# A change to a kernel

A Trainium2 kernel in raw Bass. Each change is traced through the code before it is run; then its result is given, and at the end why.

## The inputs

From the reference program:

~~~python
D_MODEL = 2048
BATCH = 1
SEQ = 128
DEPTH = 1
DEC_BATCH = 1
DEC_SEQ = 512
PAST_LEN = 128
GRID_W = 64
N_MOD = 6
EPS = 1e-6
DN_HEADS = 8
DN_DK = 128
DN_DV = 128
DN_CHUNK = 64
CONV_K = 3
QK_W = DN_HEADS * DN_DK
V_W = DN_HEADS * DN_DV
GM_GROUPS = 8
GM_CH = 128
GM_WIDTH = GM_GROUPS * GM_CH
GM_CHUNK = 128
N_IN = 2 * QK_W + 2 * V_W + 4 * DN_HEADS + 2 * GM_WIDTH + 2 * D_MODEL
PEER_HEADS = 8
PEER_NKEYS = 128
PEER_EXPERTS = PEER_NKEYS * PEER_NKEYS
PEER_DKEY = 256
PEER_TOPK = 16
PEER_TOKEN_BLOCK = 128
kernel_name = "hybrid_deltanet_gmlp_peer_diffusion_step"
_drawn_inputs = setup_inputs
def setup_inputs(seed: int = 0) -> dict:
    key = jax.random.key(seed)
    ks = jax.random.split(key, 32)
    f32 = jnp.float32
    L, D = DEPTH, D_MODEL
    nrm = lambda k, shape, scale: jax.random.normal(k, shape, f32) * scale
    dt = jnp.exp(jax.random.uniform(ks[11], (L, 2, DN_HEADS), f32, np.log(1e-3), np.log(1e-1)))
    return {
        'x_prompt': nrm(ks[0], (BATCH, SEQ, D), 1.0),
        'x_sample': nrm(ks[1], (DEC_BATCH, DEC_SEQ, D), 1.0),
        'state_delta': nrm(ks[2], (DEC_BATCH, DEPTH, 2, DN_HEADS, DN_DK, DN_DV), DN_DK ** -0.5),
        'c': nrm(ks[3], (DEC_BATCH, D), 1.0),
        'c_ctx': nrm(ks[4], (D,), 1.0),
        'w_mod': nrm(ks[5], (L, D, N_MOD * D), D ** -0.5),
        'b_mod': nrm(ks[6], (L, N_MOD * D), 0.02),
        'norm_mix': 1.0 + nrm(ks[7], (L, D), 0.02),
        'w_in': nrm(ks[8], (L, D, N_IN), D ** -0.5),
        'conv_w': nrm(ks[9], (L, CONV_K, 2 * QK_W + V_W), CONV_K ** -0.5),
        'dn_a_log': jnp.log(jax.random.uniform(ks[10], (L, 2, DN_HEADS), f32, 1.0, 16.0)),
        'dn_dt_bias': dt + jnp.log(-jnp.expm1(-dt)),
        'dn_norm': 1.0 + nrm(ks[12], (L, DN_DV), 0.02),
        'gm_norm': 1.0 + nrm(ks[13], (L, GM_WIDTH), 0.02),
        'gm_w_s': nrm(ks[14], (L, GM_GROUPS, GM_CHUNK, GM_CHUNK), GM_CHUNK ** -0.5),
        'gm_b_s': 1.0 + nrm(ks[15], (L, GM_GROUPS, GM_CHUNK), 0.02),
        'w_branch_a': nrm(ks[16], (L, V_W, D), V_W ** -0.5),
        'w_branch_b': nrm(ks[17], (L, GM_WIDTH, D), GM_WIDTH ** -0.5),
        'w_out': nrm(ks[18], (L, D, D), D ** -0.5),
        'norm_ffn': 1.0 + nrm(ks[19], (L, D), 0.02),
        'peer_w_query': nrm(ks[20], (L, D, PEER_HEADS, PEER_DKEY), D ** -0.5),
        'peer_sub_keys': nrm(ks[21], (L, PEER_HEADS, 2, PEER_NKEYS, PEER_DKEY // 2), (PEER_DKEY // 2) ** -0.5),
        'peer_u': nrm(ks[22], (L, PEER_EXPERTS, D), D ** -0.5),
        'peer_v': nrm(ks[23], (L, PEER_EXPERTS, D), PEER_HEADS ** -0.5),
        'norm_final': 1.0 + nrm(ks[24], (D,), 0.02),
    }
def setup_inputs(seed=0):
    import zlib
    import numpy as np
    out = dict(_drawn_inputs(seed))
    spreads = {}
    factors = {'dn_norm': 22.505,
     'gm_norm': 20.016,
     'gm_b_s': 22.832,
     'norm_ffn': 10.89,
     'norm_final': 8.146}
    for name, (base, spread) in spreads.items():
        noise = np.random.default_rng([zlib.crc32(name.encode()), seed]).standard_normal(out[name].shape)
        drawn = base * np.exp(spread * noise) if base else spread * noise
        out[name] = __import__('jax').numpy.asarray(drawn.astype(out[name].dtype))
    for name, factor in factors.items():
        out[name] = (out[name] * factor).astype(out[name].dtype)
    return out
~~~

## The kernel

This version passes the check below. Parts that the changes do not touch are left out, as marked.

~~~python
import math
from contextlib import ExitStack
import numpy as np
import concourse.bass as bass
from concourse import mybir
from concourse.alu_op_type import AluOpType as ALU
ACT = mybir.ActivationFunctionType
AX_X = mybir.AxisListType.X
F32 = mybir.dt.float32
I32 = mybir.dt.int32
U32 = mybir.dt.uint32
P = 128
# ... lines 13 to 24 left out
TILE = 2048
# ... lines 26 to 35 left out
DENSE = 224
SPARE = 2 * P - DENSE
PARTS = P // SPARE
HALF = 64
TOKENS = 8
GROUPS = DENSE // TOKENS
# ... lines 42 to 62 left out
RING, E, HL, C, DD, BG, ARENA = 0, 8192, 12288, 20480, 32768, 41216, 50176
def allocate(nc, ctx):
# ... lines 65 to 89 left out
    t.ring = t.m[:, RING:RING + 4 * TILE].rearrange("p (s n) -> p s n", s=4)
# ... lines 91 to 93 left out
    def sem(name):
        t.own.append(nc.alloc_semaphore(name, t.cleared.pop(0) if t.cleared else None))
# ... lines 96 to 115 left out
    for g, first, nb in ((c, 0, 1), (l, 1, 4), (p, 1, 1), (r, 2, 3)):
        g.cond, g.first, g.nb, g.nt, g.ctx = min(first, 1), first, nb, nb * P, first == 0
        g.d = lambda o, n: at(DD + o, n)
        g.vg = at(C + H * g.nt, H * g.nt)
        g.on, g.gm = (at(C + i * H * g.nt, H * g.nt).rearrange("p (h n) -> p h n", h=H) for i in (0, 2))
    for g in (c, l):
        g.heads = at(C, 3 * H * g.nt).rearrange("p (w n) -> p w n", n=g.nt)
        g.o_all = at(DD, g.nb * HD).rearrange("p (b h n) -> p b h n", b=g.nb, h=H)
    c.h, l.h = tiled(C + 8192, P), tiled(HL, LAT)
# ... lines 125 to 127 left out
    c.x, p.x, r.x = blocks(at(C + 3072, D), 1), blocks(at(DD + 2048, D), 1), blocks(at(HL, 3 * D), 3)
    c.part, p.part, r.part = at(DD + 6144, COL), at(C + 4096, COL), at(C, 3 * COL)
    c.junk, p.junk, r.junk = at(DD + 6656, COL), at(C + 4608, COL), at(C + 1536, COL)
    c.gt1, p.gt1, r.gt1 = at(C + 5120, D), at(DD + 4096, D), at(C + 4096, D)
    c.norm2, p.norm2, r.norm2 = at(DD + 4096, D), at(C + 5120, D), at(C + 2048, D)
    c.h2, p.h2, r.h2 = blocks(at(BG + 6144, D), 1), blocks(at(C + 6144, D), 1), blocks(at(C, 3 * D), 3)
    c.h2t, p.h2t, r.h2t = tiled(DD, P), tiled(DD + 4096, P), tiled(DD, 3 * P)
    for g, routed, temp in ((c, BG + 8192, C + 8192), (p, BG + 8576, C + 4096), (r, BG + 6144, HL + 3488)):
# ... lines 136 to 140 left out
        g.search = C + 8192 if g is r else E
    c.more, l.more = C + 3072, BG
    c.index, c.weight, c.dots = (at(BG + 8192 + i * P, P) for i in range(3))
    l.index, l.weight, l.dots = (at(BG + i * 4 * P, 4 * P) for i in range(3))
    c.best, c.key0, c.key1 = (at(C + 8192 + i * P, P) for i in range(3))
    l.best, l.key0, l.key1 = (at(BG + 1536 + i * 4 * P, 4 * P) for i in range(3))
    c.scratch, l.scratch = at(C + 8576, 1184), at(BG + 3072, 4736)
    for g in (c, l):
        g.index = g.index.bitcast(I32)
    t.slot = [at(o, D) for o in (BG, BG + D, BG + 2 * D, DD + 6400, E + D, E, HL + D, HL + 2 * D, HL + 3 * D,
                                    C + 10240, BG + 6144)]
    t.mod_slot = [at(BG + s * TILE, TILE) for s in range(3)]
    m = C + 10240
# ... lines 154 to 162 left out
    for total, index, weight, dots, picks in (
# ... lines 164 to 169 left out
        t.segments.append(seg)
# ... lines 171 to 177 left out
def tile_slot(t, n):
    return t.ring[:, (t.tiles + n) % 4, :]
def tile_done(e, t, n):
    e.wait_ge(t.tile_done, t.tiles + n + 1)
def load_tile(e, t, src, n, tile):
    g = t.tiles + n
    after(e, t.tile_done, g - 3)
    e.dma_start(t.ring[:, g % 4, 0:src.shape[2]], src[tile]).then_inc(t.full[g % 4], 16)
# ... lines 186 to 229 left out
def take(t, counts, slots, base=0, extra=()):
    t.ids = [*range(base, base + slots), *extra]
    out, t.slots, t.held = [], len(t.ids), t.rows
    for n in counts:
        n = min(n, ROWS - t.rows)
        out.append(range(t.rows, t.rows + n))
# ... lines 236 to 263 left out
def gather_ahead(pool, nc, t, a, slots=(0, 1, 2)):
    for i, s in enumerate(slots):
# ... lines 266 to 289 left out
def use_rows(dve, nc, t, rows):
    for e in rows:
        slot, full, landed = t.place[e]
        dve.wait_ge(full, landed)
        if turns(t, e):
            weigh(dve, nc, t, e)
        use_row(dve, nc, t, e, slot)
# ... lines 297 to 302 left out
def modulation(nc, t, a):
    groups = M_FIRST
    tiles = 4 * groups
    x = [t.m[:, DD:DD + D]] + [t.m[:, C + i * D:C + (i + 1) * D] for i in range(NB - 1)]
# ... lines 307 to 408 left out
def mixer_input(nc, t, a):
    c, l = t.group[:2]
    x = [t.m[:, DD:DD + D]] + [t.m[:, C + i * D:C + (i + 1) * D] for i in range(NB - 1)]
# ... lines 412 to 438 left out
def qkv(nc, t, a, g, block):
# ... lines 440 to 453 left out
    behind = take(t, [0] * tiles if ctx else [2] + [4, 5] * 10 + [4, 2, 0], 6)
# ... lines 455 to 530 left out
    def _(dve):
# ... lines 532 to 552 left out
        for n in range(tiles):
# ... lines 554 to 559 left out
            use_rows(dve, nc, t, behind[n])
# ... lines 561 to 629 left out
def deltanet(nc, t, a, g, block):
# ... lines 631 to 647 left out
    behind = take(t, [4] * loads, 3, 6)
# ... lines 649 to 696 left out
    def _(pool):
# ... lines 698 to 708 left out
        def state(n, r, j, b):
# ... lines 710 to 715 left out
            elif j == 0:
# ... lines 717 to 728 left out
        for n, at in enumerate(order):
# ... lines 730 to 744 left out
    def _(pe):
# ... lines 746 to 814 left out
        for n, at in enumerate(order):
# ... lines 816 to 830 left out
    def _(dve):
# ... lines 832 to 880 left out
        for n, at in enumerate(order):
            r, j, b = at
            for k in range(1, LEVELS):
# ... lines 884 to 887 left out
                elif k == 2:
                    nc.vector.tensor_tensor(kd, banks(6), wide(tail, P), ALU.mult)
                elif k == 3:
# ... lines 891 to 893 left out
                elif n + 1 < 2 * nb and k == 4:
                    differences(n + 1, *order[n + 1])
                elif n + 1 < 2 * nb and k == 5:
                    strict(n + 1, *order[n + 1])
                if n < loads and k in (1, 2, 3, 5):
                    use_rows(dve, nc, t, behind[n][k * 3 // 4:k * 3 // 4 + 1])
# ... lines 900 to 912 left out
    def _(act):
# ... lines 914 to 916 left out
        def exponents(n):
            for u in range(2):
                for i, (ap, scale) in enumerate(((m_, -1.0), (qk[n % 2], 1.0))):
# ... lines 920 to 949 left out
def branches(nc, t, a, g, block):
# ... lines 951 to 965 left out
    behind = take(t, [0] * (2 * H + 1) if ctx else [5, 4] * (H // 2) + [34] + [5] * (H - 2) + [4, 0], 4)
# ... lines 967 to 981 left out
    def _(pool):
# ... lines 983 to 986 left out
        for n in range(H):
# ... lines 988 to 992 left out
            elif n:
# ... lines 994 to 1059 left out
    def _(dve):
# ... lines 1061 to 1073 left out
        for n in range(H):
# ... lines 1075 to 1081 left out
            use_rows(dve, nc, t, z_behind[n])
        use_rows(dve, nc, t, vg_behind)
# ... lines 1084 to 1101 left out
        for n in range(H):
# ... lines 1103 to 1109 left out
            use_rows(dve, nc, t, u_behind[n])
# ... lines 1111 to 1147 left out
def merge(nc, t, a, g, block):
# ... lines 1149 to 1153 left out
    behind = take(t, [0] * KD if ctx else [2] * 5 + [1] * 9 + [0, 0] if nb == 1 else [10] * (KD - 2) + [4, 0], 5)
# ... lines 1155 to 1160 left out
    def _(sp):
        for n in range(1, KD):
            for s, name in enumerate(("w_ga", "w_a", "w_gb", "w_b")):
# ... lines 1164 to 1180 left out
    def _(pe):
        if joined:
            pe.wait_ge(t.u_read, H)
        for n in range(KD):
            for s, (x, chunks) in enumerate(((h, KD), (on, H), (h, KD), (gm, H))):
# ... lines 1186 to 1223 left out
    def _(dve):
        if joined:
            dve.wait_ge(t.mix_read, H)
        for n in range(KD):
# ... lines 1228 to 1236 left out
            use_rows(dve, nc, t, behind[n])
# ... lines 1238 to 1243 left out
def merge_one(nc, t, a, g, block):
# ... lines 1245 to 1247 left out
    behind = take(t, [0] * 16 if ctx else [2] * 5 + [1] * 9 + [0, 0], 5)
# ... lines 1249 to 1276 left out
    def _(pe):
# ... lines 1278 to 1286 left out
        for c in range(4):
            for s, (x, tiles) in enumerate(((h, 4), (g.on, 2), (h, 4), (g.gm, 2))):
# ... lines 1289 to 1337 left out
    def _(dve):
        if not ctx:
            dve.wait_ge(t.mix_read, H)
        for c in range(4):
            for u, dst in ((0, row_part), (1, other)):
# ... lines 1343 to 1349 left out
                if not u:
                    use_rows(dve, nc, t, behind[4 * c])
                    use_rows(dve, nc, t, behind[4 * c + 1])
            dve.wait_ge(part_done, 2 * c + 2)
            nc.vector.tensor_tensor(row_part, row_part, other, ALU.add).then_inc(sum_done, 1)
            use_rows(dve, nc, t, behind[4 * c + 2])
            use_rows(dve, nc, t, behind[4 * c + 3])
# ... lines 1357 to 1361 left out
def output_projection(nc, t, a, g, block):
# ... lines 1363 to 1369 left out
    behind = take(t, [4, 4, 4, 4, 4, 4, 3, 3, 2, 0, 0, 0] if last else [0] * (4 * nb), 4)
    if last:
        x_c, gt_c, norm_c = (t.m[:, o:o + D] for o in (C + 8192, C + 10240, HL + 6144))
# ... lines 1373 to 1386 left out
    def _(act):
        if ctx:
            act.wait_ge(t.merged_done, 4)
        elif last:
# ... lines 1391 to 1440 left out
    def _(dve):
# ... lines 1442 to 1456 left out
        elif last:
            dve.wait_ge(t.ahead, t.loaded)
        for c in range(4):
            for b in range(nb):
# ... lines 1461 to 1467 left out
                use_rows(dve, nc, t, behind[nb * c + b])
# ... lines 1469 to 1476 left out
    def _(pool):
        if last:
            pool.wait_ge(x2_in, 16 * nb)
        elif ctx:
# ... lines 1481 to 1491 left out
def expert_input(nc, t, a, g, block):
    nb, x, h2, h2t = g.nb, g.x, g.h2, g.h2t
# ... lines 1494 to 1498 left out
    def _(act):
# ... lines 1500 to 1503 left out
        for b in range(nb):
            for k in range(4):
                act.wait_ge(turned, 4 * b + k + 1)
                nc.scalar.activation(h2t[:, 4 * k:4 * k + 4, b * P:(b + 1) * P],
# ... lines 1508 to 1538 left out
def scores(nc, t, a, g, block):
    nb, nt, ctx, h2t = g.nb, g.nt, g.ctx, g.h2t
# ... lines 1541 to 1564 left out
    if spread:
        shared = lambda o, n: t.m[:, C + o:C + o + n]
# ... lines 1567 to 1573 left out
    behind = take(t, [10, 3, 3, 2, 3, 3, 3, 2, 0] if nb == 3 else [0 if ctx else 4] + [0] * H, 4 if nb == 3 else 3)
    @block.sync
    def _(sp):
# ... lines 1577 to 1583 left out
        elif nb == 1:
            for n, name in enumerate(("w_ga", "w_a", "w_gb", "w_b")):
# ... lines 1586 to 1623 left out
    def _(pe):
# ... lines 1625 to 1634 left out
        for n in range(tiles):
            after(pe, query_done, n - 3)
            tile_full(pe, t, n)
            project(pe, t.ps[:, n % 4, 0:nt], tile_slot(t, n), h2t).then_inc(t.tile_done, 1)
# ... lines 1639 to 1675 left out
    def _(dve):
# ... lines 1677 to 1728 left out
                dve.wait_ge(spread_step, 5 * (h - 1) + 5)
            at, by16, by4 = (place_f[:, u * n5:(u + 1) * n5] for u in range(3))
            first, second = spot_f[:, 0:n5], spot_f[:, n5:2 * n5]
            step.step(nc.vector.scalar_tensor_tensor(out=first, in0=by4, scalar=float(FULL - FULL * TOPK // FEW),
                                                     in1=by16, op0=ALU.add, op1=ALU.max))
            for out, w in ((down[0], TOPK), (down[1], FEW)):
                ins = nc.vector.scalar_tensor_tensor(out=out, in0=first, scalar=-float(w), in1=at, op0=ALU.mult,
                                                     op1=ALU.add)
            step.step(ins)
            ins = nc.vector.scalar_tensor_tensor(out=second, in0=down[1], scalar=float(FULL * FEW - FULL * TOPK),
                                                 in1=down[0], op0=ALU.add, op1=ALU.max)
            if h < spread:
                ins.then_inc(spot_done, 1)
            else:
                step.step(ins)
            if h < spread:
                return
            spots = far[1] if spread else onehot
            ins = nc.vector.tensor_tensor(spots.rearrange("p (m j) -> p m j", j=TOPK),
                                          spot_f.unsqueeze(2).to_broadcast([P, 2 * n5, TOPK]),
                                          t.iota.unsqueeze(1).to_broadcast([P, 2 * n5, TOPK]), ALU.is_equal)
            step.step(ins)
            for u in range(2):
                four = spots[:, u * nb * 256:(u + 1) * nb * 256].rearrange("p (b k j) -> p b k j", b=nb, k=TOPK)
                ins = nc.vector.tensor_tensor(
                    four, four, keyf[h % 2][u].unsqueeze(2).to_broadcast([P, nb, TOPK, TOPK]), ALU.mult)
            step.step(ins)
            for u in range(2):
                ins = nc.vector.tensor_reduce(
                    key[u][:, :, h, :],
                    spots[:, u * nb * 256:(u + 1) * nb * 256].rearrange("p (b k j) -> p b k j", b=nb, k=TOPK),
                    AX_X, ALU.add)
            step.step(ins)
        def nearest(h):
            dve.wait_ge(near_done, h + 1)
            for u in range(2):
                ins = nc.vector.tensor_reduce(
                    key[u][:, :, h, :],
                    far[h % 2][:, u * nb * 256:(u + 1) * nb * 256].rearrange("p (b k j) -> p b k j", b=nb, k=TOPK),
                    AX_X, ALU.min)
            ins.then_inc(keys_done, 1)
        dve.wait_ge(t.x_spilled, 16 * (NB - 1 + g.first + nb))
        use_rows(dve, nc, t, behind[0])
        for h in range(H):
            top(2 * h)
            top(2 * h + 1)
            route(h)
            if 0 < h < spread + 1 and h < H - 1:
                nearest(h - 1)
            use_rows(dve, nc, t, behind[h + 1])
            if ctx and h % 2 == 1 and h < H - 1:
                mod_finish(dve, nc, t, (m0 + 2 * h + 2) // 4 - 1)
        if ctx:
            mod_finish(dve, nc, t, M_REST - 1)
        if spread:
            nearest(H - 2)
        flat = g.best.rearrange("p (m k) -> p m k", k=TOPK)
        step.step(nc.vector.tensor_copy(total, flat[:, :, 0]))
        nc.vector.tensor_tensor(flat, flat, wide(total, TOPK), ALU.subtract).then_inc(exp_done, 1)
        nc.vector.scalar_tensor_tensor(out=g.index, in0=g.key0, scalar=float(NKEYS), in1=g.key1,
                                       op0=ALU.mult, op1=ALU.add).then_inc(index_done, 1)
        dve.wait_ge(exp_done, 2)
        step.step(nc.vector.tensor_reduce(total, flat, AX_X, ALU.add))
        step.step(nc.vector.reciprocal(total, total))
        nc.vector.tensor_tensor(g.weight.rearrange("p (m k) -> p m k", k=TOPK), flat, wide(total, TOPK),
                                ALU.mult).then_inc(index_done, 1)
        dve.wait_ge(index_done, 2)
    t.tiles += tiles
def experts(nc, t, a, block):
    r = t.group[3]
    lead, spare, last = t.segments[1:]
    base = t.tiles
    ring = [t.ring[:, (base + i) % 4, :] for i in range(4)]
    full = [t.sem(f"ex_full{i}") for i in range(3)]
    (tile, act_done, keys_ps, keys_kept, hot_done, gate_ps, gated, bank_done, kept_done, spare_in, spare_ps, spare_kept,
     aux_in, consts_in, fin_step, fin_root, y_done, folded, turned, joined, squared, norm_step, dense_out) = (
        t.sem("ex_" + n) for n in (
            "tile", "act_done", "keys_ps", "keys_kept", "hot_done", "gate_ps", "gated", "bank_done", "kept_done",
            "spare_in", "spare_ps", "spare_kept", "aux_in", "consts_in", "fin_step", "fin_root", "y_done",
            "folded", "turned", "joined", "squared", "norm_step", "dense_out"))
# ... lines 1809 to 1815 stand in the diff
    kept = t.m[:, C + 8192:C + 8192 + KD * DENSE].rearrange("p (c n) -> p c n", n=DENSE)
    fresh = [t.m[:, C + 11776 + i * DENSE:C + 11776 + (i + 1) * DENSE] for i in range(2)]
    turned_keys = t.m[:, BG + 7296:BG + 7296 + 3 * DENSE].rearrange("p (i n) -> p i n", n=DENSE)
    key0, key1, weight = (turned_keys[:, i] for i in range(3))
    junk = t.m[:, BG + 7296:BG + 7296 + COL]
    gt, norm = t.m[:, DD:DD + D], t.m[:, DD + D:DD + 2 * D]
    x = [t.m[:, DD + 2 * D:DD + 3 * D], ring[3], t.m[:, DD + 2 * D:DD + 3 * D], lead.total, spare.total]
    finals = ((lead, P), (spare, SPARE), (last, P))
    rows_of = ((1, 0, P), (3, P - SPARE, SPARE), (4, 0, P), (2, 0, P), (3, 0, P - SPARE))
    dense = ((x[3], P), (x[4], P - SPARE))
# ... lines 1826 to 1834 stand in the diff
    bank_of = ((0, 1, 2, 3, 4, 5, 6, 7) * 2, (2, 3, 4, 5, 6, 7, 0, 1, 2, 3, 4, 5, 2, 3, 4, 5))
    turn_banks = ((6, 7), (0, 1))
    gated_by, count = [], 0
    for h in range(2):
# ... lines 1839 to 1845 stand in the diff
    behind += [range(ROWS, ROWS)] * (4 * HALF - len(behind))
    def settled(h, s):
        return sum(TOKENS for at in starts[h] if at < s)
    @block.sync
    def _(sp):
        for n in range(4 * HALF):
            if n < 3:
                sp.wait_ge(t.tile_done, base - 3 + n)
            else:
                sp.wait_ge(tile, n - 2)
            h, v = n // (2 * HALF), n % HALF
            if n // HALF % 2 == 0:
                sp.dma_start(ring[n % 3], a["peer_ut"][HALF * h + v]).then_inc(full[n % 3], 16)
            else:
                c, w, v = (0, 8, v) if v < 32 else (8, 8, v - 32) if h == 0 else (8, 4, v - 32) if v < 48 else (12, 4, v - 48)
                u = KD // w
                low = (HALF * h + u * v) * P
                sp.dma_start(ring[n % 3].rearrange("p (u n) -> p u n", u=u),
                             a["peer_v"][low:low + u * P, c * P:(c + w) * P]
                             .rearrange("(u p) n -> p u n", u=u)).then_inc(full[n % 3], 16)
        for i, (out, n) in enumerate(dense):
            b, low, _ = rows_of[3 + i]
            sp.wait_ge(y_done, 4 + i)
            sp.dma_start(a["y"][b * P + low:b * P + low + n, :], out[0:n]).then_inc(dense_out, 16)
        sp.wait_ge(dense_out, 32)
    @block.gpsimd
    def _(pool):
        for k, rows in enumerate(behind):
            if k > 1 and len(rows):
                pool.wait_ge(tile, k - 1)
            for seg, known, n in ((spare, spare_in, 16 * 11), (last, t.index_done, 1)):
                if seg.start in rows:
                    gather_until(pool, nc, t, a, seg.start)
                    pool.wait_ge(known, n)
            gather_until(pool, nc, t, a, rows.stop)
    @block.tensor
    def _(pe):
        def loaded(n):
            pe.wait_ge(full[n % 3], 16 * (n // 3 + 1))
        def turn_keys():
            pe.wait_ge(t.index_done, 2)
            pe.wait_ge(aux_in, 32)
            pe.transpose(t.ps[:, 3, 3 * P:3 * P + KD], fresh[0][0:KD, 0:P], t.ident[0:KD, 0:KD])
            for b in range(2):
                for i, ap in enumerate((r.key0, r.key1, r.weight)):
# ... lines 1891 to 1897 stand in the diff
            elif g >= 2:
                pe.wait_ge(gated, gated_by[HALF * h + starts[h][g - 2] + 1])
            for u in range(TOKENS):
                mm = pe.matmul(t.ps[:, 2 + g % 2, u * HALF:(u + 1) * HALF], weighted[i][:, u], plain[i][:, u],
                               start=True, stop=True)
            mm.then_inc(gate_ps, 1)
        def spare_sum():
            pe.wait_ge(kept_done, 16)
            pe.wait_ge(t.rows_used, spare.stop)
            for k in range(4):
                pe.matmul(t.ps[0:SPARE, 4 + k, :], t.sel[:, 0:SPARE], spare.total[:, k * COL:(k + 1) * COL],
                          start=True, stop=True).then_inc(spare_ps, 1)
        def turn(q):
            pe.wait_ge(folded, max(8, 4 * q + 4))
            after(pe, joined, 2 * (q - 1))
            for i, (low, n) in enumerate(((0, P), (P, P - SPARE))):
                for c in range(4 * q, 4 * q + 4):
                    mm = pe.transpose(t.ps[0:n, turn_banks[q % 2][i], c % 4 * P:(c % 4 + 1) * P],
                                      kept[:, c, low:low + n], t.ident[:])
            mm.then_inc(turned, 1)
        def bank_free(h, c):
            b = bank_of[h][c]
            if h == 0 and c < 8:
                if b in u_banks[0]:
                    pe.wait_ge(act_done, HALF)
            elif h == 0:
                pe.wait_ge(kept_done, c - 7)
            elif c < 8:
                if b in u_banks[1]:
                    pe.wait_ge(act_done, 2 * HALF)
                if b >= 4:
                    pe.wait_ge(spare_kept, 4)
            else:
                pe.wait_ge(folded, c - 7 if c < 12 else c - 3)
        def add_rows(h):
            n = 2 * HALF * h + HALF
            for first, w in passes[h]:
                u = KD // w
                for c in range(first, first + w):
                    if c == 0:
                        pe.wait_ge(gated, gated_by[HALF * h + closing[h]])
                    bank_free(h, c)
                    if h:
                        pe.matmul(t.ps[:, bank_of[h][c], 0:DENSE], t.ident[:], kept[:, c], start=True, stop=False)
                for s in range(HALF):
                    if s % u == 0:
                        loaded(n)
                        n += 1
                    if first == 0 and s > closing[h]:
                        pe.wait_ge(gated, gated_by[HALF * h + s])
                    for i in range(w):
                        col = (s % u * w + i) * P
                        mm = pe.matmul(t.ps[:, bank_of[h][first + i], 0:DENSE], ring[(n - 1) % 3][:, col:col + P],
                                       acts[:, s, :], start=(s == 0 and h == 0), stop=(s == HALF - 1))
                        if s == HALF - 1 and i < w - 1:
                            mm.then_inc(bank_done, 1)
                    if s % u == u - 1:
                        mm.then_inc(tile, 1)
                    if h and first == 8 and s in (16, 32):
                        turn(s // 16 - 1)
                    if h and first == 12 and s == 40:
                        turn(2)
        for h in range(2):
            for s in range(HALF):
                n = 2 * HALF * h + s
                if s >= 2:
                    pe.wait_ge(act_done, HALF * h + s - 1)
                elif h:
                    pe.wait_ge(kept_done, 8 + s + 1)
                loaded(n)
                project(pe, t.ps[:, u_banks[h][s % 2], 0:DENSE], ring[n % 3], h2t).then_inc(tile, 1)
                if h == 0 and s == starts[0][0] - 2:
                    turn_keys()
                if s in group_at[h]:
                    gates(h, group_at[h][s])
                if h and s == 20:
                    spare_sum()
            add_rows(h)
        turn(3)
    @block.scalar
    def _(act):
        def gelu(h, s):
            n = settled(h, s)
            bank = t.ps[:, u_banks[h][s % 2], 0:DENSE]
            act.wait_ge(tile, 2 * HALF * h + s + 1)
            if n:
                if s - 2 > starts[h][0]:
                    act.wait_ge(gated, gated_by[HALF * h + s - 2])
                ins = nc.scalar.activation(fresh[s % 2][:, 0:n], bank[:, 0:n], ACT.Gelu_apprx_tanh)
            if n < DENSE:
                ins = nc.scalar.activation(acts[:, s, n:DENSE], bank[:, n:DENSE], ACT.Gelu_apprx_tanh)
            ins.then_inc(act_done, 1)
        def keep_keys():
            for b, n in ((0, P), (1, P - SPARE)):
                act.wait_ge(keys_ps, b + 1)
                nc.scalar.activation(turned_keys[:, :, b * P:b * P + n],
                                     t.ps[:, 2 + b, 0:3 * P].rearrange("p (i n) -> p i n", i=3)[:, :, 0:n],
                                     ACT.Copy).then_inc(keys_kept, 1)
            nc.scalar.activation(t.gate_col, t.ps[:, 3, 3 * P:3 * P + KD], ACT.Copy).then_inc(keys_kept, 1)
            for q in range(PARTS):
                to = slice(q * SPARE, (q + 1) * SPARE)
                cols = slice(P + q * SPARE, P + (q + 1) * SPARE)
                act.dma_start(spare.index[to], r.index[P - SPARE:P, cols]).then_inc(spare_in, 16)
                act.dma_start(spare.weight[to], r.weight[P - SPARE:P, cols]).then_inc(spare_in, 16)
                if q < PARTS - 1:
                    act.dma_start(spare.total[to], spare.total[P - SPARE:P]).then_inc(spare_in, 16)
        def keep(i):
            for c in range(8 * i, 8 * i + 8):
                if c % 8 < 7:
                    act.wait_ge(bank_done, c + 1 - i)
                else:
                    act.wait_ge(tile, HALF + 32 * (i + 1))
                nc.scalar.activation(kept[:, c], t.ps[:, bank_of[0][c], 0:DENSE], ACT.Copy).then_inc(kept_done, 1)
        def fold(i):
            first, w = passes[1][i]
            act.wait_ge(keys_kept, 3)
            for c in range(first, first + w):
                if c < first + w - 1:
                    act.wait_ge(bank_done, 14 + c + 1 - i)
                else:
                    act.wait_ge(tile, 3 * HALF + 4 * (first + w))
                nc.scalar.activation(kept[:, c], t.ps[:, bank_of[1][c], 0:DENSE], ACT.Copy,
                                     scale=t.gate_col[:, c:c + 1]).then_inc(folded, 1)
        def keep_spare():
            for k in range(4):
                act.wait_ge(spare_ps, k + 1)
                nc.scalar.activation(spare.total[0:SPARE, k * COL:(k + 1) * COL], t.ps[0:SPARE, 4 + k, :],
                                     ACT.Copy).then_inc(spare_kept, 1)
        def load_x(i):
            b, low, n = rows_of[i]
            act.dma_start(x[i][0:n], t.x_rows[b, low:low + n]).then_inc(x_in[i], 16)
        def square(i):
            seg, n = finals[i]
            one = ss[0:n, i:i + 1]
            act.wait_ge(fin_step, 4 * i + 2)
            nc.scalar.activation(x[i][0:n], seg.total[0:n], ACT.Square, accum_out=one).then_inc(fin_root, 1)
            act.wait_ge(fin_step, 4 * i + 3)
            nc.scalar.activation(one, one, ACT.Sqrt).then_inc(fin_root, 1)
        def squares(q):
            for i, (out, n) in enumerate(dense):
                act.wait_ge(joined, 2 * q + i + 1)
                after(act, squared, 2 * q + i)
                nc.scalar.activation(junk[0:n], out[0:n, q * COL:(q + 1) * COL], ACT.Square,
                                     accum_out=part_ss[0:n, i, q:q + 1]).then_inc(squared, 1)
        def store(i):
            b, low, n = rows_of[i]
            act.wait_ge(y_done, i + 1)
            act.dma_start(a["y"][b * P + low:b * P + low + n, :], finals[i][0].total[0:n]).then_inc(y_out[i], 16)
        act.dma_start(t.pick_iota, a["c_iota"]).then_inc(aux_in, 16)
        act.dma_start(fresh[0][0:KD, 0:P], t.mod_rows[1, (GT2 - GT1) * D:(GT2 - GT1 + 1) * D]
                      .rearrange("(c p) -> c p", p=P)).then_inc(aux_in, 16)
        for h in range(2):
            for s in range(HALF):
                gelu(h, s)
                if h == 0 and s == 4:
                    t.near(act, H - 2)
                if h == 0 and s == 7:
                    t.soften(act)
                if h == 0 and s == starts[0][0] - 2:
                    keep_keys()
                gelu_rows(act, nc, t, behind[2 * HALF * h + s])
                if h and s == 20:
                    keep_spare()
            if h:
                act.wait_ge(t.x_spilled, 16 * (2 * NB - 1))
                act.dma_start(gt, row(t, GT2, 1)).then_inc(consts_in, 16)
                act.dma_start(norm, a["norm_final"].partition_broadcast(P)).then_inc(consts_in, 16)
                load_x(0)
                act.wait_ge(gate_ps, 2 * GROUPS)
                load_x(1)
            for s in range(HALF):
                k = 2 * HALF * h + HALF + s
                gelu_rows(act, nc, t, behind[k])
                if h:
                    if s in (5, 9):
                        square(s // 9)
                    if s in (7, 11):
                        store(s // 8)
                    if s == 13:
                        load_x(2)
                    if s == 15:
                        act.wait_ge(y_out[0], 16)
                        load_x(3)
                    if s == 19:
                        act.wait_ge(y_out[1], 16)
                        load_x(4)
                    if s == 31:
                        fold(0)
                    if s == 47:
                        fold(1)
                    if s == 54:
                        squares(0)
                        squares(1)
                    if k == over_at:
                        square(2)
                        store(2)
                elif s in (31, 63):
                    keep(s // 32)
        fold(2)
        squares(2)
        squares(3)
        for i, (out, n) in enumerate(dense):
            act.wait_ge(norm_step, 2 * (i + 1))
            nc.scalar.activation(dense_ss[0:n, i:i + 1], dense_ss[0:n, i:i + 1], ACT.Sqrt).then_inc(squared, 1)
        for i in range(3):
            act.wait_ge(y_out[i], 16)
# ... lines 2104 to 2113 stand in the diff
                dve.wait_ge(aux_in, 32)
                dve.wait_ge(t.tile_done, base)
            for u in range(TOKENS):
                e = TOKENS * g + u
                nc.vector.tensor_scalar(weighted[i][:, u], t.pick_iota, key1[:, e:e + 1], weight[:, e:e + 1],
                                        ALU.is_equal, ALU.mult)
            nc.vector.tensor_tensor(plain[i], over(t.pick_iota[:, HALF * h:HALF * (h + 1)], TOKENS),
                                    wide(key0[:, TOKENS * g:TOKENS * (g + 1)], HALF),
                                    ALU.is_equal).then_inc(hot_done, 1)
        def gate(h, s):
            g = group_at[h].get(s - 1)
            if g is not None:
                bank = t.ps[:, 2 + g % 2, :].rearrange("p (u i) -> p i u", u=TOKENS)
                cols = acts[:, :, TOKENS * g:TOKENS * (g + 1)]
                dve.wait_ge(gate_ps, GROUPS * h + g + 1)
                dve.wait_ge(act_done, HALF * h + s)
                nc.vector.tensor_tensor(cols[:, 0:s], bank[:, 0:s], cols[:, 0:s], ALU.mult)
                nc.vector.tensor_copy(cols[:, s:HALF], bank[:, s:HALF]).then_inc(gated, 1)
            n = settled(h, s)
            if n:
                dve.wait_ge(act_done, HALF * h + s + 1)
                dve.wait_ge(gated, gated_by[HALF * h + s] - 1)
                nc.vector.tensor_tensor(acts[:, s, 0:n], acts[:, s, 0:n], fresh[s % 2][:, 0:n],
                                        ALU.mult).then_inc(gated, 1)
        def combine(i):
            seg, n = finals[i]
            y = seg.total[0:n]
            dve.wait_ge(consts_in, 32)
            if i == 1:
                dve.wait_ge(spare_kept, 4)
            dve.wait_ge(t.rows_used, seg.stop)
            nc.vector.tensor_tensor(y, y, gt[0:n], ALU.mult).then_inc(fin_step, 1)
            dve.wait_ge(fin_step, 4 * i + 1)
            dve.wait_ge(x_in[i], 16)
            nc.vector.tensor_tensor(y, y, x[i][0:n], ALU.add).then_inc(fin_step, 1)
        def scale(i):
            seg, n = finals[i]
            y, one = seg.total[0:n], ss[0:n, i:i + 1]
            dve.wait_ge(fin_root, 2 * i + 1)
            nc.vector.tensor_scalar(one, one, 1.0 / D, EPS, ALU.mult, ALU.add).then_inc(fin_step, 1)
            dve.wait_ge(fin_root, 2 * i + 2)
            nc.vector.reciprocal(one, one).then_inc(fin_step, 1)
            dve.wait_ge(fin_step, 4 * i + 4)
            nc.vector.scalar_tensor_tensor(out=y, in0=y, scalar=one, in1=norm[0:n], op0=ALU.mult,
                                           op1=ALU.mult).then_inc(y_done, 1)
        def join(q):
            dve.wait_ge(turned, q + 1)
            for i, (out, n) in enumerate(dense):
                dve.wait_ge(x_in[3 + i], 16)
                cols = out[0:n, q * COL:(q + 1) * COL]
                nc.vector.tensor_tensor(cols, t.ps[0:n, turn_banks[q % 2][i], :], cols, ALU.add).then_inc(joined, 1)
# ... lines 2165 to 2173 stand in the diff
                if h:
                    if s in (5, 9):
                        combine(s // 9)
                    if s in (6, 10):
                        scale(s // 10)
                    if s == 54:
                        join(0)
                        join(1)
                    if k == over_at:
                        combine(2)
                        scale(2)
        join(2)
        join(3)
        for i, (out, n) in enumerate(dense):
            one = dense_ss[0:n, i:i + 1]
            dve.wait_ge(squared, 7 + i)
            nc.vector.tensor_reduce(one, part_ss[0:n, i, :], AX_X, ALU.add).then_inc(norm_step, 1)
            dve.wait_ge(norm_step, 2 * i + 1)
            nc.vector.tensor_scalar(one, one, 1.0 / D, EPS, ALU.mult, ALU.add).then_inc(norm_step, 1)
        for i, (out, n) in enumerate(dense):
            one = dense_ss[0:n, i:i + 1]
            dve.wait_ge(squared, 9 + i)
            nc.vector.reciprocal(one, one).then_inc(norm_step, 1)
            dve.wait_ge(norm_step, 5 + i)
            nc.vector.scalar_tensor_tensor(out=out[0:n], in0=out[0:n], scalar=one, in1=norm[0:n], op0=ALU.mult,
                                           op1=ALU.mult).then_inc(y_done, 1)
def build(nc, a):
    with ExitStack() as ctx:
        t = allocate(nc, ctx)
        context, latent, lead, rest = t.group
        t.own, older = [], []
        def retire():
            nonlocal older
            t.cleared += older
            older = []
            for sem in t.own:
                nc.gpsimd.sem_clear(sem)
                nc.release_semaphore(sem)
                older.append(sem.num)
            t.own = []
        modulation(nc, t, a)
        retire()
        mixer_input(nc, t, a)
        retire()
        with nc.Block() as block:
            qkv(nc, t, a, context, block)
        retire()
        with nc.Block() as block:
            deltanet(nc, t, a, context, block)
            branches(nc, t, a, context, block)
        retire()
        with nc.Block() as block:
            merge_one(nc, t, a, context, block)
            output_projection(nc, t, a, context, block)
            expert_input(nc, t, a, context, block)
            scores(nc, t, a, context, block)
            qkv(nc, t, a, latent, block)
        retire()
        with nc.Block() as block:
            deltanet(nc, t, a, latent, block)
            branches(nc, t, a, latent, block)
            merge_one(nc, t, a, lead, block)
        retire()
        with nc.Block() as block:
            output_projection(nc, t, a, lead, block)
            expert_input(nc, t, a, lead, block)
            scores(nc, t, a, lead, block)
            merge(nc, t, a, rest, block)
            output_projection(nc, t, a, rest, block)
            expert_input(nc, t, a, rest, block)
            scores(nc, t, a, rest, block)
            experts(nc, t, a, block)
def feature_tiles(w):
    k, n = w.shape
    return np.ascontiguousarray(w.reshape(k // P, P, n // P, P).transpose(2, 1, 0, 3)).reshape(n // P, P, k)
def row_tiles(w):
    n, kq = w.shape[1] // COL, w.shape[0] // (4 * P)
    return np.ascontiguousarray(w.reshape(kq, 4, P, n, COL).transpose(3, 0, 2, 1, 4)).reshape(kq * n, P, TILE)
def constants():
    i = np.arange(P)
# ... lines 2254 to 2256 left out
    for level in range(LEVELS):
        b = 2 ** level
        half = (i // b) % 2
        lower.append(-((i[:, None] // (2 * b) == i[None, :] // (2 * b)) & (half[:, None] == 1) & (half[None, :] == 0)).astype(np.float32))
# ... lines 2261 to 2310 left out
def kernel(**inputs):
    import concourse.bacc as bacc
    from concourse.bass_utils import run_bass_kernel_spmd
    arrays = lay_out({k: np.asarray(v) for k, v in inputs.items()})
    nc = bacc.Bacc("TRN2", target_bir_lowering=False, num_devices=1)
    a = {k: nc.dram_tensor(k, v.shape, F32, kind="ExternalInput").ap() for k, v in arrays.items()}
    a |= {k: nc.dram_tensor(k, v, F32, kind="ExternalOutput").ap() for k, v in OUTS.items()}
# ... lines 2318 to 2321 left out
~~~

## The check

Each version is built for the chip and then run in the instruction-level simulator with its race detector on. The run must end, and the outputs must be finite and agree with the reference within bounds. A version can fail by a data race, a semaphore race, a deadlock, NaN or inf, wrong values, a read of memory that it has not written, or a refusal by the build. The simulator fills memory that was never written with NaN and refuses most reads of bytes that still belong to an earlier tile.

## Change 1, to the kernel above

~~~diff
--- before.py
+++ after.py
@@ -1809,7 +1809,7 @@
     y_out = [t.sem(f"ex_y_out{i}") for i in range(3)]
     x_in = [t.sem(f"ex_x_in{i}") for i in range(5)]
     h2t = r.h2t[:, :, 0:DENSE]
-    hots = ring[3], t.m[:, C + 8192:C + 8192 + TILE]
+    hots = ring[3], t.m[:, C:C + TILE]
     weighted = [ap[:, 0:TOKENS * P].rearrange("p (u n) -> p u n", u=TOKENS) for ap in hots]
     plain = [ap[:, TOKENS * P:TOKENS * (P + HALF)].rearrange("p (u n) -> p u n", u=TOKENS) for ap in hots]
     acts = t.m[:, E:E + HALF * DENSE].rearrange("p (i n) -> p i n", n=DENSE)
@@ -1826,9 +1826,10 @@
     ss, part_ss, dense_ss = t.stat[:, 0:3], t.stat[:, 8:16].rearrange("p (i q) -> p i q", i=2), t.stat[:, 16:18]
     starts = [[12 + 7 * g // 4 for g in range(GROUPS)], [6 + 2 * g for g in range(GROUPS)]]
     group_at = [{s: g for g, s in enumerate(starts[h])} for h in range(2)]
-    hot_after = [{}, {s - 1: [g] for s, g in group_at[1].items()}]
-    for g, s in enumerate(starts[0]):
-        hot_after[0].setdefault(max(s - 2, starts[0][0] - 1), []).append(g)
+    hot_after = [{}, {}]
+    for h in range(2):
+        for g, s in enumerate(starts[h]):
+            hot_after[h].setdefault(max(s - 2, starts[h][0] - 1), []).append(g)
     closing = [starts[h][-1] + 1 for h in range(2)]
     u_banks = ((6, 7), (0, 1))
     passes = (((0, 8), (8, 8)), ((0, 8), (8, 4), (12, 4)))
@@ -1839,7 +1840,7 @@
         for s in range(HALF):
             count += (s - 1 in group_at[h]) + (s > starts[h][0])
             gated_by.append(count)
-    counts = [0] * 8 + [2, 2, 2, 1] * 14 + [1, 2, 1, 1, 2] * 12 + [1, 2, 1, 1] + [2, 1, 2, 2] * 16 + [1] + [1, 2, 1, 1] * 15
+    counts = [0] * 7 + [2, 2, 2, 1] * 14 + [2] + [1, 1, 2, 1, 1, 2, 1, 1, 2, 1] * 6 + [1, 1, 2, 1] + [2, 2, 2, 2, 2, 2, 2, 2, 2, 1] * 6 + [2] * 4 + [1, 1, 1, 1, 2] * 12
     behind = take(t, counts, 4)
     assert t.rows == ROWS
     over_at = max(k for k, rows in enumerate(behind) if len(rows)) + 1
@@ -1891,7 +1892,7 @@
                     mm = pe.transpose(t.ps[:, 2 + b, i * P:(i + 1) * P], ap[:, b * P:(b + 1) * P], t.ident[:])
                 mm.then_inc(keys_ps, 1)
         def gates(h, g):
-            n, i = GROUPS * h + g, 0 if h else g % 2
+            n, i = GROUPS * h + g, g % 2
             pe.wait_ge(hot_done, n + 1)
             if h and g < 2:
                 pe.wait_ge(kept_done, 12)
@@ -2104,10 +2105,8 @@
     @block.vector
     def _(dve):
         def hot(h, g):
-            n, i = GROUPS * h + g, 0 if h else g % 2
-            if h:
-                dve.wait_ge(gate_ps, n)
-            elif n > 1:
+            n, i = GROUPS * h + g, g % 2
+            if n > 1:
                 dve.wait_ge(gate_ps, n - 1)
             elif n == 0:
                 dve.wait_ge(keys_kept, 3)
@@ -2165,9 +2164,9 @@
         for h in range(2):
             for s in range(HALF):
                 gate(h, s)
-                use_rows(dve, nc, t, behind[2 * HALF * h + s])
                 for g in hot_after[h].get(s, ()):
                     hot(h, g)
+                use_rows(dve, nc, t, behind[2 * HALF * h + s])
             for s in range(HALF):
                 k = 2 * HALF * h + HALF + s
                 use_rows(dve, nc, t, behind[k])
~~~

### Trace

1. The diff, hunk by hunk.
 - `hots[1]` moves from `C + 8192` to `C`, TILE = 2048 columns. `weighted[1]` and `plain[1]` are views of it.
 - `hot_after[1]` is now built like `hot_after[0]`, with key `max(s - 2, starts[h][0] - 1)`.
 - `counts` is rewritten: rows of `behind`, gather slots unchanged (4).
 - `gates`: the buffer index is `g % 2` in both halves.
 - `hot`: same index, and the wait for h = 1 goes from `gate_ps >= n` to `gate_ps >= n - 1`.
 - The Vector loop calls `hot` before `use_rows`.

2. `counts`. Old sum: 14·7 = 98, 12·7 = 84, 5, 16·7 = 112, 1, 15·5 = 75, in all 375. New sum: 98, 2, 6·13 = 78, 5, 6·19 = 114, 8, 12·6 = 72, in all 377. `take` caps each count with `min(n, ROWS - t.rows)`, so since the passing version reached ROWS with 375, `assert t.rows == ROWS` still holds. New length: 7 + 56 + 1 + 60 + 4 + 60 + 4 + 60 = 252, padded to 256. `over_at` stays at most 252, inside the last 64 trips (192 to 255), and after the `combine(0)`/`combine(1)` trips. This closes.

3. Double buffering for h = 1. Group n writes a buffer last read by group n - 2, whose matmuls bring `gate_ps` to n - 1. `hot` waits `gate_ps >= n - 1`. For n = 28 it waits for 27, and group 26 had counted by then. The index parity is consistent, because GROUPS = 28 is even. Does Vector wait for a matmul that itself needs a later Vector step? Group g = 2 of h = 1 has start 10 and its `hot` at s = 8. It needs `gate_ps >= 29`, from group 0's matmuls at PE s = 6. Those need `hot_done >= 29`, given at Vector s = 5, and `kept_done >= 12`. No cycle shows.

4. Who owns the new bytes at C? E = 8192, C = 20480, HALF = 64, DENSE = 224. The code has `acts = t.m[:, E:E + HALF * DENSE]`, that is columns 8192 to 8192 + 14336 = 22528. `hots[1]` is columns 20480 to 22528. So the new `hots[1]` is exactly the last 2048 columns of `acts`. Row i of `acts` starts at 8192 + 224·i. Row 55 starts at 20512, which is column 32 of `hots[1]`. The used part, 1536 columns, ends at 22016, inside row 61. Rows 55 to 60 lie wholly inside it.

5. Could those rows of `acts` be idle while `hots[1]` is in use? The projection for s = 55 comes late, but `gate` does not wait for it: `nc.vector.tensor_copy(cols[:, s:HALF], bank[:, s:HALF])` stores gate values into every row from s to 63, from the first group on. With `starts[0]` = 12, 13, 15, 17, 19, 20, ..., group 0 is stored at Vector s = 13 into rows 13 to 63, columns 0 to 7. Its row 55 lands on columns 20512 to 20519, which is `weighted[1][:, 0]`, columns 32 to 39. The rows are therefore live from s = 13.

6. First collision, by hand. At Vector s = 11, `hot_after[0]` gives groups 0 and 1 (max(10, 11) and max(11, 11)). `hot(0, 1)` writes `weighted[1]` and `plain[1]` at C and brings `hot_done` to 2. PE runs `gates(0, 1)` at s = 13. Its waits are `hot_done >= 2`, and for h = 0, g = 1 neither the `kept_done` branch nor `elif g >= 2` applies. It then reads `weighted[1][:, 0]`, all 128 columns.
 Meanwhile Vector at s = 13 runs `gate(0, 13)` for group 0. It waits `gate_ps >= 1`, counted by group 0's matmuls at PE s = 12, and `act_done >= 13`, counted by ScalarE for s = 0 to 12. Then it writes row 55, columns 0 to 7.

7. Is there any order between that Vector write and the PE read of group 1? PE read before the write would need a wait on `gate_ps >= 2` in `gate`; it waits for only 1. Write before the read would need a `gated` wait in `gates`; that starts at g = 2. PE s = 13 waits `act_done >= 12` and the ring's `full`, neither of which depends on this Vector store. The engines are independent processors ordered only by semaphores, as the Trainium skill's Architecture page states, and unsynchronised access to the same memory is a real hazard. The two accesses touch the same bytes with nothing ordering them.

8. A second place. When h = 0 ends, PE reads `acts[:, s, :]` for all 64 rows in `add_rows(0)`, both passes. Vector at h = 1, s = 6 runs `hot(1, 1)`, n = 29, which waits `gate_ps >= 28`. That count is met at PE s = 59 of h = 0, before `add_rows(0)`. Vector's `gate(1, s)` up to s = 6 has no settled columns and no group, so it adds no wait, and `hot_done` is not an input to it. `use_rows` waits on gathers, in lines left out, and nothing printed ties it to the reads of rows 55 to 61. This overwrite is thus also unordered on the printed lines.

9. Values. Apart from timing, `hot(0, 3)` at s = 15 and each later odd group overwrite stored gate values of earlier groups in rows 55 to 61, and Vector's stores corrupt one-hots before use. Finite wrong numbers would follow at the end of the run, in the dense outputs. ScalarE also writes `acts[:, 55, n:DENSE]` at s = 55 into bytes that late odd groups still read.

10. Moving `hot` before `use_rows` puts no write into the gather slots (BG, BG + D, BG + 2D, DD + 6400) and does not touch this overlap; it closes.

11. Weighing. The overlap of `hots[1]` with rows 54 to 63 of `acts` is certain from the printed constants. The first effect is the unordered pair of step 6, at s = 13 of the first half, long before the outputs are compared. With the race detector on, the data race comes ahead of wrong values. The forecast is a failure by a data race, with wrong values as the runner-up.

Verdict before the run: it fails with a data race (chance of passing: 3 in 100).

### Result

The version failed with a data race.

~~~text
RaceCondition: Single-core race (core 0)
WRITE(arena_sb) without proper synchronization with prior op READ(arena_sb) which is PE instruction #7143, but this WRITE is only synchronized with PE instructions through #7126.
Prior Instruction I-20903 :  PE Matmult wait:S[ex_hot_done]>=2 out=[dt.float32@ps_set+1536:[[4096, 128], [1, 64]]] in=[dt.float32@arena_sb_set+21504:[[50176, 128], [1, 64]], dt.float32@arena_sb_set+20480:[[50176, 128], [1, 128]]] start_tensor_calc=True stop_tensor_calc=True tile_size=(128, 128) tile_position=(0, 0) 
Current Instruction I-26452 : DVE TensorCopy out=[dt.float32@arena_sb_set+11104:[[50176, 128], [224, 51], [1, 8]]] in=[dt.float32@ps_set+1037:[[4096, 128], [1, 51], [64, 8]]]  update:S[ex_gated]++1
~~~

## Trying a fix

Steps 4 to 7 found this: PE's read at 20480, after `hot_done` 2, is `weighted[1][:, 0]`; DVE's write at 11104 is `acts` row 13, 51 rows of stride 224. The repair needs bytes outside `acts`, `kept` and the totals; columns 224 to 383 of each `r.h2t` chunk serve.

~~~diff
--- before.py
+++ after.py
@@ -1810,7 +1810,8 @@
     x_in = [t.sem(f"ex_x_in{i}") for i in range(5)]
     h2t = r.h2t[:, :, 0:DENSE]
-    hots = ring[3], t.m[:, C:C + TILE]
-    weighted = [ap[:, 0:TOKENS * P].rearrange("p (u n) -> p u n", u=TOKENS) for ap in hots]
-    plain = [ap[:, TOKENS * P:TOKENS * (P + HALF)].rearrange("p (u n) -> p u n", u=TOKENS) for ap in hots]
+    weighted = [ring[3][:, 0:TOKENS * P].rearrange("p (u n) -> p u n", u=TOKENS),
+                r.h2t[:, 0:TOKENS, DENSE:DENSE + P]]
+    plain = [ring[3][:, TOKENS * P:TOKENS * (P + HALF)].rearrange("p (u n) -> p u n", u=TOKENS),
+             r.h2t[:, TOKENS:2 * TOKENS, DENSE:DENSE + HALF]]
     acts = t.m[:, E:E + HALF * DENSE].rearrange("p (i n) -> p i n", n=DENSE)
     kept = t.m[:, C + 8192:C + 8192 + KD * DENSE].rearrange("p (c n) -> p c n", n=DENSE)
~~~

The projections read only columns 0 to 223 of each chunk; the one-hots end at 352 of 384. `tile_done >= base` puts the first write after the earlier projections, and the last `gelu` waits for a projection after the last gate before `gt`, `norm` and `x` are loaded. Double buffering stays in both halves. The risks are the left-out layout of `tiled`, a late user of those columns, and the new row counts. The printed order makes a pass likely. Chance of passing: 86 in 100.

The patched version passed the check.

The run confirms that moving the second buffer out of `acts` cures the fault; the patched version was not run on a chip. It adds no wait and keeps both buffers in both halves, so nothing is given up. The later loads of `gt`, `norm` and `x[0]` over this buffer rest on the `tile` wait in `gelu`. The shape that `tiled` gives and the place of the totals were taken from left-out lines.

## Why change 1 failed

The rule is code arithmetic plus the Trainium skill's Architecture page: engines are ordered only by semaphores, so two views that hold needed values at the same time must have disjoint bytes, and views that use the same bytes in turn on different engines need a wait between their uses. Before the change, `C + 8192` lay beyond `acts`, which ends at column 22528.

A chip would be harmed too (not run): `hot(0, 3)` at s = 15 overwrites gate values already stored in row 55, in any timing.

The trace in hindsight. The forecast was right. Step 4 decided it, and steps 6 and 7 name the reported pair exactly.

Step 8 is false: "nothing printed ties it to the reads". The printed Pool block has `pool.wait_ge(tile, k - 1)` before it issues `behind[k]`, and `use_rows` has `dve.wait_ge(full, landed)`. `hot(1, 1)` runs at s = 6, after `use_rows` of `behind[133]`, whose count is 2. Its gather follows `tile` >= 132, past the 128 tiles that end with `add_rows(0)`. That rests on gather code left out, and on the row cap not emptying this trip.

Step 9's wrong values did not show in a run: the race was reported first.

To carry over. When a scratch buffer moves to a new offset, compute the column range of every view over that region, and check whether a live array is written ahead across all its rows, as `acts` is here through its view `cols[:, s:HALF]`.
